# A change to a kernel

A Trainium2 kernel in Tile for eight cores. Each change is traced through the code before it is run; then its result is given, and at the end why.

## The inputs

From the reference program:

~~~python
D_MODEL = 1024
BATCH = 1
SEQ = 256
DEPTH = 1
DEC_BATCH = 1
DEC_SEQ = 1024
PAST_LEN = 128
GRID_W = 64
GLA_HEADS = 4
GLA_DK = 128
GLA_DV = 256
GLA_RANK = 16
GLA_GATE_NORM = 16.0
GLA_CHUNK = 64
GLA_QK = GLA_HEADS * GLA_DK
GLA_V = GLA_HEADS * GLA_DV
ATT_HEADS = 8
ATT_KV_HEADS = 2
ATT_HD = 128
ATT_Q = ATT_HEADS * ATT_HD
ATT_KV = ATT_KV_HEADS * ATT_HD
ROPE_THETA = 10000.0
Q_BLOCK = 128
N_EXPERTS = 16
CAPACITY_FACTOR = 2
EXPERT_FF = 2048
EPS = 1e-6
IN_SPLITS = (GLA_QK, GLA_QK, GLA_V, GLA_V, GLA_RANK, GLA_RANK, ATT_Q, ATT_KV, ATT_KV, D_MODEL, D_MODEL)
D_IN = GLA_QK * 2 + GLA_V * 2 + GLA_RANK * 2 + ATT_Q + ATT_KV * 2 + D_MODEL * 2
kernel_name = 'hybrid_gla_gqa_ec_encoder'
_drawn_inputs = setup_float32
def setup_float32(seed: int = 0) -> dict:
    key = jax.random.key(0)
    ks = jax.random.split(key, 24)
    L = DEPTH
    def nrm(k, shape, scale):
        return jax.random.normal(k, shape, jnp.float32) * scale
    return {
        'x_prompt': nrm(ks[0], (BATCH, SEQ, D_MODEL), 1.0),
        'x_sample': nrm(ks[1], (DEC_BATCH, DEC_SEQ, D_MODEL), 1.0),
        'norm_mix': 1.0 + nrm(ks[2], (L, D_MODEL), 0.02),
        'w_in': nrm(ks[3], (L, D_MODEL, D_IN), D_MODEL ** -0.5),
        'w_gk_f': nrm(ks[4], (L, GLA_RANK, GLA_QK), GLA_RANK ** -0.5),
        'b_gk_f': nrm(ks[5], (L, GLA_QK), 0.1),
        'w_gk_b': nrm(ks[6], (L, GLA_RANK, GLA_QK), GLA_RANK ** -0.5),
        'b_gk_b': nrm(ks[7], (L, GLA_QK), 0.1),
        'gla_norm': 1.0 + nrm(ks[8], (L, GLA_DV), 0.02),
        'q_norm': 1.0 + nrm(ks[9], (L, ATT_HD), 0.02),
        'k_norm': 1.0 + nrm(ks[10], (L, ATT_HD), 0.02),
        'w_o_gla': nrm(ks[11], (L, GLA_V, D_MODEL), GLA_V ** -0.5),
        'w_o_att': nrm(ks[12], (L, ATT_Q, D_MODEL), ATT_Q ** -0.5),
        'w_out': nrm(ks[13], (L, D_MODEL, D_MODEL), D_MODEL ** -0.5),
        'norm_ffn': 1.0 + nrm(ks[14], (L, D_MODEL), 0.02),
        'w_router': nrm(ks[15], (L, D_MODEL, N_EXPERTS), D_MODEL ** -0.5),
        'w_e_gate': nrm(ks[16], (L, N_EXPERTS, D_MODEL, EXPERT_FF), D_MODEL ** -0.5),
        'w_e_up': nrm(ks[17], (L, N_EXPERTS, D_MODEL, EXPERT_FF), D_MODEL ** -0.5),
        'w_e_down': nrm(ks[18], (L, N_EXPERTS, EXPERT_FF, D_MODEL), EXPERT_FF ** -0.5),
    }
def setup_float32(seed=0):
    import zlib
    import numpy as np
    out = dict(_drawn_inputs(seed))
    spreads = {}
    factors = {'norm_mix': 3.031,
     'b_gk_f': 3.864,
     'b_gk_b': 3.975,
     'gla_norm': 5.108,
     'q_norm': 8.0,
     'k_norm': 8.0,
     'norm_ffn': 3.506}
    for name, (base, spread) in spreads.items():
        noise = np.random.default_rng([zlib.crc32(name.encode()), seed]).standard_normal(out[name].shape)
        drawn = base * np.exp(spread * noise) if base else spread * noise
        out[name] = __import__('jax').numpy.asarray(drawn.astype(out[name].dtype))
    for name, factor in factors.items():
        out[name] = (out[name] * factor).astype(out[name].dtype)
    return out
def setup_inputs():
    return {k: jnp.asarray(v).astype(jnp.bfloat16) for k, v in setup_float32(0).items()}
~~~

## The kernel

This version passes the check below. Parts that the changes do not touch are left out, as marked.

~~~python
from contextlib import ExitStack
import numpy as np
import concourse.bass as bass
from concourse import mybir
F32 = mybir.dt.float32
F16 = mybir.dt.float16
BF16 = mybir.dt.bfloat16
I16 = mybir.dt.int16
ALU = mybir.AluOpType
ACT = mybir.ActivationFunctionType
AX = mybir.AxisListType
G8 = [list(range(8))]
EPS = 1e-6
NT = 10
NCMP = 5
T = 1280
GQ, GK, GV, GG, RF, AQ, AK, AV, ZA = 0, 512, 1024, 2048, 3072, 3104, 4128, 4384, 4640
def input_shard_spec():
    e = ("core_a", "core_b", "hbm")
    return {
        "w_e_gate": (None, e, None, None),
        "w_e_up": (None, e, None, None),
        "w_e_down": (None, e, None, None),
    }
def _tables():
    t = np.arange(1024)
    inv = 10000.0 ** (-np.arange(0, 64, 2, dtype=np.float32) / np.float32(64))
    ang = np.concatenate([(t // 64)[:, None] * inv, (t % 64)[:, None] * inv], axis=-1).astype(np.float32)
    sgn = np.stack([-np.sin(ang), np.sin(ang)], -1).reshape(1024, 128)
    cs = np.stack([np.repeat(np.cos(ang), 2, axis=-1), sgn], 1).reshape(8, 128, 2, 128).transpose(1, 0, 2, 3)
    j = np.arange(128)[:, None]
    i = np.arange(128)[None, :]
    same = (j // 64) == (i // 64)
    masks = np.stack([(same & (i >= j)), (same & (i <= j)), (j < i)], 1).astype(np.int16)
    return np.ascontiguousarray(cs.astype(np.float16)), np.ascontiguousarray(masks)
def kernel(tc, ins, outs):
    nc = tc.nc
    V, S, PE, PL, SY = nc.vector, nc.scalar, nc.tensor, nc.gpsimd, nc.sync
    es = ExitStack()
    pid = nc.partition_id()
    kvr = pid // 4
    gr = pid % 4
    cs_np, masks_np = _tables()
    cs_d = nc.inline_tensor(cs_np, name="rope_tab")
    masks_d = nc.inline_tensor(masks_np, name="mask_tab")
    id16_d = nc.inline_tensor(np.eye(128, dtype=np.float16), name="id16_tab")
    id32_d = nc.inline_tensor(np.eye(128, dtype=np.float32), name="id32_tab")
    iota_d = nc.inline_tensor(np.tile(np.arange(128, dtype=np.float16)[None], (128, 1)), name="iota_tab")
    cm_np = np.ones((128, T), np.float16)
    cm_np[:, 0::64] = 0
    cm_d = nc.inline_tensor(cm_np, name="chunk_tab")
    p_ = np.arange(128)[:, None]
    r_ = np.arange(8)[None, :]
    sidx = (r_ % 4) * 256 + 2 * p_ + r_ // 4
    pidx = (r_ % 4) * 64 + (r_ // 4) * 32 + p_ % 32
    key_np = np.stack([f(i) for i in (sidx, pidx) for f in (lambda i: 1.0 - i * 2.0 ** -23, lambda i: (2048 - i) * 2.0 ** -120)], 2).astype(np.float32)
    key_d = nc.inline_tensor(key_np, name="key_tab")
    sh_np = np.zeros((32, 224), np.float32)
    sh_np[np.arange(32), 96 + np.arange(32)] = 1.0
    sh_d = nc.inline_tensor(sh_np, name="shift_tab")
    cp = es.enter_context(tc.sbuf_pool(name="persist", bufs=1))
    wp = es.enter_context(tc.sbuf_pool(name="stream", bufs=6))
    id16 = cp.tile([128, 128], F16, name="id16")
    id32 = cp.tile([128, 128], F32, name="id32")
    iota = cp.tile([128, 128], F16, name="iota")
    masks = cp.tile([128, 3, 128], I16, name="masks")
    ones_bf = cp.tile([128, 128], BF16, name="ones_bf")
    S.preload_act_table_set("natural_log_exp_and_others")
    epst = cp.tile([128, 1], F32, name="epst")
    ones16 = cp.tile([128, 1], F16, name="ones16")
    nm = cp.tile([128, 8], BF16, name="nm")
    nff = cp.tile([128, 8], BF16, name="nff")
    gn = cp.tile([128, 2], BF16, name="gn")
    gn32 = cp.tile([128, 2], F32, name="gn32")
    bgk = cp.tile([128, 2], BF16, name="bgk")
    nbgk = cp.tile([128, 2], F32, name="nbgk")
    mbgk = cp.tile([128, 2], F32, name="mbgk")
    qkn = cp.tile([128, 256], BF16, name="qkn")
    wrt = cp.tile([128, 8, 16], BF16, name="wrt")
    wrs = cp.tile([128, 8, 16], F16, name="wrs")
    xo = cp.tile([128, 1024], BF16, name="xo")
    xop = cp.tile([32, 1024], BF16, name="xop")
    battn = cp.tile([128, 8, 160], F16, name="battn")
    x1T = cp.tile([128, 8, 160], F16, name="x1T")
    h2 = cp.tile([128, 1024], F16, name="h2")
    h2p = cp.tile([32, 1024], F16, name="h2p")
    shz = cp.tile([32, 224], F32, name="shz")
    ones32 = cp.tile([32, 128], F32, name="ones32")
    half16 = cp.tile([128, 1], F16, name="half16")
    zero18 = cp.tile([128, 18], F16, name="zero18")
    crank = cp.tile([128, 8], F32, name="crank")
    kc = cp.tile([128, 4], F32, name="kc")
    affa = cp.tile([128, 2, 16], F32, name="affa")
    asend = cp.tile([128, 8, 4], F32, name="asend")
    arecv = cp.tile([128, 8, 4], F32, name="arecv")
    aff, affp = affa[:, 0, :], affa[:32, 1, :]
    PL.memset(epst[:], EPS)
    PL.memset(ones_bf[:], 1.0)
    SY.dma_start(out=id16[:], in_=id16_d[:, :])
    ea = ExitStack()
    ap2 = ea.enter_context(tc.sbuf_pool(name="a2", bufs=1))
    ep1 = ExitStack()
    ap1 = ep1.enter_context(tc.sbuf_pool(name="a1", bufs=1))
    ps = ea.enter_context(tc.psum_pool(name="psa", bufs=2))
    def after(later, first):
        tc.add_manual_dep(later.ins, first.ins.name, mybir.DependencyInfo(mybir.DependencyClass.NoSync, mybir.DependencyReason.DATA), reason="queue order")
    def rsqrt(o, a, n, np_):
        i = S.activation(out=o, in_=a, func=ACT.Ln, scale=1.0 / n, bias=epst[:np_, :])
        S.activation(out=o, in_=o, func=ACT.Exp, scale=-0.5)
        return i
    def mmt(shape, dt=F32, name="mm"):
        return ps.tile(shape, dt, tag="mm", bufs=2, name=name)
    def tpt(shape, dt=F16, name="tp"):
        return ps.tile(shape, dt, tag="tp", bufs=2, name=name)
    def bgt(shape, dt=F32, name="bg"):
        return ps.tile(shape, dt, tag="bg", bufs=2, name=name)
    xs, xp = ins["x_sample"], ins["x_prompt"]
    win = ins["w_in"][0].rearrange("(k p) c -> p k c", p=128)
    w1 = ap1.tile([128, 8, 512], BF16, name="w1")
    w2 = ap1.tile([128, 8, 256], BF16, name="w2")
    wr_ = ap1.tile([128, 8, 32], BF16, name="wr_")
    csA = ap1.tile([128, 2, 2, 128], F16, name="csA")
    csB = ap1.tile([128, 6, 2, 128], F16, name="csB")
    cmk = ap2.tile([128, 512], F16, name="cmk")
    wgk = ap2.tile([32, 2, 128], BF16, name="wgk")
    hh = (pid // 2) * 128
    hTs = ap1.tile([128, 8, 8, 128], F16, name="hTs")
    hTp = ap1.tile([128, 8, 8, 32], F16, name="hTp")
    hms = ap1.tile([128, 8, 128], F16, name="hms")
    hmp = ap1.tile([128, 8, 32], F16, name="hmp")
    rown = ap1.tile([32, 160], F16, name="rown")
    rall = ap2.tile([32, 8, 160], F16, name="rall")
    hoT = ap2.tile([128, 8, 160], F16, name="hoT")
    xc = ap1.tile([128, 1024], BF16, name="xc")
    xcp = ap1.tile([32, 1024], BF16, name="xcp")
    TO = [8, 9, 0, 1, 2, 3, 4, 5, 6, 7]
    def load_w1(i):
        off = (AQ + pid * 128, AK + kvr * 128, AV + kvr * 128, GV + pid * 128)[i]
        SY.dma_start(out=w1[:, :, i * 128:(i + 1) * 128], in_=win[:, :, bass.ds(off, 128)])
    SY.dma_start(out=xcp[:], in_=xp[0, bass.ds(pid * 32, 32), :])
    SY.dma_start(out=xc[:], in_=xs[0, bass.ds(pid * 128, 128), :])
    S.dma_start(out=nm[:], in_=ins["norm_mix"][0].rearrange("(k p) -> p k", p=128))
    SY.dma_start(out=wr_[:], in_=win[:, :, RF:RF + 32])
    for i in range(4):
        load_w1(i)
    SY.dma_start(out=csA[:], in_=cs_d[:, 0:2])
    qk_b = lambda n: ins[n][0:1, :].broadcast_to([128, 128])
    PL.dma_start(out=qkn[:, 0:128], in_=qk_b("q_norm"))
    PL.dma_start(out=qkn[:, 128:256], in_=qk_b("k_norm"))
    PL.memset(wgk[:], 0.0)
    for key, x_ap, np_, dst in (("p", xcp, 32, hmp), ("s", xc, 128, hms)):
        junk = ap1.tile([128, 1024], BF16, tag="junk", bufs=1, name="junk")
        st = ap1.tile([128, 2], F32, tag="st", bufs=2, name="st")
        S.activation(out=junk[:np_], in_=x_ap[:], func=ACT.Square, accum_out=st[:np_, 0:1])
        rsqrt(st[:np_, 1:2], st[:np_, 0:1], 1024, np_)
        h = ap1.tile([128, 1024], F16, tag="h", bufs=2, name="h")
        V.tensor_scalar(out=h[:np_], in0=x_ap[:], scalar1=st[:np_, 1:2], scalar2=None, op0=ALU.mult)
        tp = tpt([128, 8, 128])
        for k in range(8):
            PE.transpose(tp[:, k, :np_], h[:np_, k * 128:(k + 1) * 128], id16[:np_, :np_])
        V.tensor_tensor(out=dst[:], in0=tp[:, :, :np_], in1=nm[:].unsqueeze(2).broadcast_to([128, 8, np_]), op=ALU.mult)
    pr = mmt([128, 512])
    for k in range(8):
        PE.matmul(pr[:32, 0:128], lhsT=wr_[:, k, :], rhs=hms[:, k, :], start=(k == 0), stop=(k == 7))
    for k in range(8):
        PE.matmul(pr[:32, 128:160], lhsT=wr_[:, k, :], rhs=hmp[:, k, :], start=(k == 0), stop=(k == 7))
    S.activation(out=rown[:], in_=pr[:32, 0:160], func=ACT.Copy, scale=-1.0)
    with tc.collective(replica_groups=G8, shared_outs=[hTp[:], hTs[:], rall[:]], sems=3) as cc:
        incp = cc.remote_dma_broadcast_einops(hTp[:].rearrange("p r k t -> p r (k t)"), hmp[:].rearrange("p k t -> p (k t)"), remote_sem=cc.sems[0], repeat="R p f -> S p R f")
        incs = cc.remote_dma_broadcast_einops(hTs[:].rearrange("p r k t -> p r (k t)"), hms[:].rearrange("p k t -> p (k t)"), remote_sem=cc.sems[1], repeat="R p f -> S p R f")
        cc.wait_inc(cc.sems[0], incp, acquire=[hTp[:]])
        incr = cc.remote_dma_broadcast_einops(rall[:], rown[:], remote_sem=cc.sems[2], repeat="R p f -> S p R f")
        cc.wait_inc(cc.sems[1], incs, acquire=[hTs[:]])
        cc.wait_inc(cc.sems[2], incr, acquire=[rall[:]])
    hTq = ap1.tile([128, 2, 8, 128], F16, name="hTq")
    qv = lambda u: (hTq[:, u].rearrange("p k (r t) -> p r k t", r=4), hTp[:, u * 4:u * 4 + 4])
    V.tensor_copy(out=qv(0)[0], in_=qv(0)[1])
    S.activation(out=qv(1)[0], in_=qv(1)[1], func=ACT.Copy)
    queue = [None]
    def late(out, in_):
        d = SY.dma_start(out=out, in_=in_)
        if queue[0] is not None:
            after(d, queue[0])
        queue[0] = d
# ... lines 185 to 189 left out
    late(masks[:], masks_d[:, :, :])
    PL.dma_start(out=wgk[0:16, 0, :], in_=ins["w_gk_f"][0][:, bass.ds(hh, 128)])
    PL.dma_start(out=wgk[16:32, 1, :], in_=ins["w_gk_b"][0][:, bass.ds(hh, 128)])
    PL.dma_start(out=bgk[:, 0:1], in_=ins["b_gk_f"][0, bass.ds(hh, 128)].rearrange("(p o) -> p o", o=1))
    PL.dma_start(out=bgk[:, 1:2], in_=ins["b_gk_b"][0, bass.ds(hh, 128)].rearrange("(p o) -> p o", o=1))
    PL.memset(ones16[:], 1.0)
    PL.memset(half16[:], 0.5)
    PL.memset(ones32[:], 1.0)
    PL.memset(zero18[:], 0.0)
    PL.memset(crank[:, 0:NCMP], 64.0 * (8 - NCMP))
    PL.memset(crank[:, NCMP:8], 64.0 * (8 - NCMP) - 0.5)
    def stream(src):
        w = wp.tile([128, 8, 512], BF16, tag="w8", name="w8")
        late(w[:], src)
        return w
# ... lines 205 to 211 left out
    late(iota[:], iota_d[:, :])
    late(kc[:], key_d[:, bass.ds(pid, 1), :].rearrange("p a b -> p (a b)"))
    late(shz[:], sh_d[:, :])
    kview = lambda n: ins[n][0].rearrange("(k p) c -> p k c", p=128)
# ... lines 216 to 218 left out
    rsq = ap2.tile([128, 10], F32, name="rsq")
    vv = ap2.tile([128, 10, 256], F16, name="vv")
    qkT = ap2.tile([128, 2, T], F16, name="qkT")
    qT, kT = qkT[:, 0, :], qkT[:, 1, :]
    gqT = ap2.tile([128, T], F16, name="gqT")
    gkT = ap2.tile([128, T], F16, name="gkT")
# ... lines 225 to 227 left out
    def pA(t):
        p = pst[t] = mmt([128, 512])
        for k in range(8):
            PE.matmul(p[:], lhsT=hTs[:, t, k, :] if t < 8 else hTq[:, t - 8, k, :], rhs=w1[:, k, :], start=(k == 0), stop=(k == 7))
    def pB(t):
        p = pst[t]
        G = ap1.tile([128, 256], F16, tag="G32", bufs=2, name="G32")
        jk = ap1.tile([128, 256], BF16, tag="jk", bufs=1, name="jk")
        st = ap1.tile([128, 4], F32, tag="st4", bufs=3, name="st4")
        S.activation(out=jk[:, 0:128], in_=p[:, 0:128], func=ACT.Square, accum_out=st[:, 0:1])
        S.activation(out=jk[:, 128:256], in_=p[:, 128:256], func=ACT.Square, accum_out=st[:, 1:2])
        rsqrt(st[:, 2:4], st[:, 0:2], 128, 128)
        S.activation(out=vv[:, t, :], in_=p[:, 256:512], func=ACT.Copy)
# ... lines 241 to 245 left out
        A = ap1.tile([128, 2, 128], F16, tag="ropeA", bufs=2, name="ropeA")
        B = ap1.tile([128, 2, 128], F16, tag="ropeB", bufs=2, name="ropeB")
        Y = ap1.tile([128, 2, 128], F16, tag="ropeY", bufs=2, name="ropeY")
        g3_ = G[:].rearrange("p (a i) -> p a i", a=2)
        sw = G[:].rearrange("p (a i w) -> p a i w", a=2, w=2)[:, :, :, ::-1]
        PL.tensor_tensor(out=B[:].rearrange("p a (i w) -> p a i w", w=2), in0=sw, in1=tab[:, 1, :].rearrange("p (i w) -> p i w", w=2).unsqueeze(1).broadcast_to([128, 2, 64, 2]), op=ALU.mult)
        V.tensor_tensor(out=A[:], in0=g3_, in1=tab[:, 0, :].unsqueeze(1).broadcast_to([128, 2, 128]), op=ALU.mult)
        lastv[0] = V.tensor_tensor(out=Y[:], in0=A[:], in1=B[:], op=ALU.add)
        ropeY[t] = Y
    def rope_T(t):
        tp = tpt([128, 2, 128])
        for a in range(2):
            PE.transpose(tp[:, a, :], ropeY[t][:, a, :], id16[:])
        S.activation(out=qkT[:, :, t * 128:(t + 1) * 128], in_=tp[:], func=ACT.Copy)
    def proj_cols(c0, n):
        pb = bgt([128, 2, 512])
        for u, (wt, dst, sc) in enumerate(((w2[:, :, 128:256], gkT, 1.0), (w2[:, :, 0:128], gqT, 128.0 ** -0.5))):
            for k in range(8):
                rhs = hTs[:, c0 // 128:c0 // 128 + 4, k, :] if c0 < 1024 else hTp[:, :, k, :]
                PE.matmul(pb[:, u, :n].rearrange("p (a b) -> p a b", b=rhs.shape[-1]), lhsT=wt[:, k, :], rhs=rhs, start=(k == 0), stop=(k == 7))
            S.activation(out=dst[:, c0:c0 + n], in_=pb[:, u, :n], func=ACT.Copy, scale=sc)
    qs = [ap2.tile([128, T], F16, tag="q16", bufs=2, name="q16") for _ in range(2)]
    khT = [ap2.tile([128, 10, 128], F16, tag="khm", bufs=2, name="khm") for _ in range(2)]
    Pm = [ap2.tile([128, 10, 128], F16, tag="Pm", bufs=2, name="Pm") for _ in range(2)]
    kh = [ap2.tile([128, 20], F32, tag="dT", bufs=2, name="dT") for _ in range(2)]
    for d in range(2):
        PL.memset(Pm[d][:], 0.0)
    gst = {}
    def gtmp(tag, dt=F32):
        return ap2.tile([128, 512], dt, tag=tag, bufs=1, name=tag)
    segs = [(0, 512), (512, 512), (1024, 256)]
    def g1(s_):
        c0, n = segs[s_]
        pb = bgt([128, 2, 512])
        for d in range(2):
            rhs = rall[:, s_ * 4:s_ * 4 + 4, 0:128] if s_ < 2 else rall[:, :, 128:160]
            PE.matmul(pb[:, d, :n].rearrange("p (a b) -> p a b", b=rhs.shape[-1]), lhsT=wgk[:, d, :], rhs=rhs, start=True, stop=True)
        for d in range(2):
# ... lines 284 to 288 left out
            S.activation(out=u[:, :n], in_=u[:, :n], func=ACT.Ln, bias=1.0)
            gst[s_, d] = [u, sp_]
    def g2(s_, d):
        c0, n = segs[s_]
        u, sp_ = gst[s_, d]
        V.tensor_tensor(out=sp_[:, :n], in0=sp_[:, :n], in1=u[:, :n], op=ALU.max)
        b = u
# ... lines 296 to 301 left out
        S.activation(out=n_[:, :n], in_=b[:, :n], func=ACT.Exp, scale=1.0 / 16)
        S.activation(out=e[:, :n], in_=b[:, :n], func=ACT.Exp, scale=-1.0 / 16)
        gst[s_, d] = [e, n_]
    def g3(s_, d):
        c0, n = segs[s_]
        e, n_ = gst[s_, d]
        nb = n // 64
        dT = kh[d][:, c0 // 64:c0 // 64 + nb]
        V.tensor_tensor(out=n_[:, :n], in0=n_[:, :n], in1=gkT[:, c0:c0 + n], op=ALU.mult)
        V.tensor_copy(out=dT, in_=e[:, :n].rearrange("p (c i) -> p c i", i=64)[:, :, 63 if d == 0 else 0])
        V.tensor_tensor(out=e[:, :n], in0=e[:, :n], in1=gqT[:, c0:c0 + n], op=ALU.mult)
        PL.tensor_copy(out=qs[d][:, c0:c0 + n], in_=e[:, :n])
        kh_ = gtmp("g_k%d" % d, F16)
        V.tensor_tensor(out=kh_[:, :n].rearrange("p (c i) -> p c i", i=64), in0=n_[:, :n].rearrange("p (c i) -> p c i", i=64),
                        in1=dT.unsqueeze(2).broadcast_to([128, nb, 64]), op=ALU.mult)
        gst[s_, d] = [e, n_, kh_]
    def g4(s_):
        c0, n = segs[s_]
        t0, nt = c0 // 128, n // 128
        pb = bgt([128, 2, 4, 128])
        for d in range(2):
            e, n_, kh_ = gst[s_, d]
            for t in range(nt):
                cs_ = slice(t * 128, (t + 1) * 128)
# ... lines 326 to 331 left out
    ET = mybir.EngineType
    ms = ExitStack()
    otp = ap2.tile([128, 2, 128], F16, name="otp")
    agp = ap2.tile([128, 8 * 256 + 256], F16, name="agp")
    ast = {}
    def a1_pe(n):
        sample = n < 8
        kb, c0 = (8, 0) if sample else (2, 1024)
        nk = kb * 128
        sp = bgt([128, 1024])
        for c in range(0, nk, 512):
            w = min(512, nk - c)
            PE.matmul(sp[:, c:c + w], lhsT=qT[:, n * 128:(n + 1) * 128], rhs=kT[:, c0 + c:c0 + c + w], start=True, stop=True)
        st = ap2.tile([128, 4], F32, tag="ast", bufs=3, name="ast")
        Pt = ap2.tile([128, 1024], F16, tag="Pt", bufs=2, name="Pt")
        ast[n] = [kb, c0, nk, st, Pt, sp]
    def a1_dve(n):
        kb, c0, nk, st, Pt, sp = ast[n]
        V.reduce_max(out=st[:, 0:1], in_=sp[:, :nk], axis=AX.X)
        V.scalar_tensor_tensor(out=st[:, 1:2], in0=st[:, 0:1], scalar=-1.0, in1=rsq[:, n:n + 1], op0=ALU.mult, op1=ALU.mult)
    def a1_act(n):
        kb, c0, nk, st, Pt, sp = ast[n]
        S.activation(out=Pt[:, :nk], in_=sp[:, :nk], func=ACT.Exp, bias=st[:, 1:2], scale=rsq[:, n:n + 1], accum_out=st[:, 2:3])
    def a2_dve(n):
        kb, c0, nk, st, Pt, sp = ast[n]
        V.reciprocal(out=st[:, 3:4], in_=st[:, 2:3])
        D = ap2.tile([128, 128], F16, tag="rdiag", bufs=2, name="rdiag")
        V.tensor_scalar(out=D[:], in0=id16[:], scalar1=st[:, 3:4], scalar2=None, op0=ALU.mult)
        ast[n].append(D)
    def a2_pe(n):
        kb, Pt, D = ast[n][0], ast[n][4], ast[n][6]
        PT = ap2.tile([128, 8, 128], F16, tag="PT", bufs=2, name="PT")
        for k0 in range(0, kb, 4):
            kn = min(4, kb - k0)
            tp = tpt([128, 4, 128], F32)
            for k in range(k0, k0 + kn):
                PE.matmul(tp[:, k - k0, :], lhsT=Pt[:, k * 128:(k + 1) * 128], rhs=D[:], start=True, stop=True)
            S.activation(out=PT[:, k0:k0 + kn, :], in_=tp[:, :kn, :], func=ACT.Copy)
        ast[n] += [None, PT]
    def a2_act(n):
        pass
    def a3_pe(n):
        kb, c0, PT = ast[n][0], ast[n][1], ast[n][8]
        o = mmt([128, 512])
        for k in range(kb):
            PE.matmul(o[:, :128], lhsT=vv[:, c0 // 128 + k, 0:128], rhs=PT[:, k, :], start=(k == 0), stop=(k == kb - 1))
        ast[n].append(o)
    def a3_dve(n):
        S.activation(out=battn[:, n, 0:128] if n < 8 else otp[:, n - 8, :], in_=ast[n][9][:, :128], func=ACT.Copy)
    S16 = [ap2.tile([128, 20, 128], F16, tag="S16", bufs=2, name="S16") for _ in range(2)]
# ... lines 382 to 384 left out
    def su(d, q, g0):
        seq = order[d][q]
        if g0 == 0:
            has_state[d][seq[0]] = False
            prev[d] = None
        grp = seq[g0:min(g0 + 8, len(seq) - 1)]
        up = bgt([128, 2, 4, 128])
        slot, cnt = {}, [0, 0]
# ... lines 393 to 397 left out
        for u, c in enumerate(grp):
            nxt, sl = seq[g0 + u + 1], slot[c]
            st = ap2.tile([128, 128], F32, tag="st%d" % d, bufs=2, name="stt")
            if prev[d] is None:
                V.tensor_copy(out=st[:], in_=sl)
            else:
                V.scalar_tensor_tensor(out=st[:], in0=prev[d][:], scalar=kh[d][:, c:c + 1], in1=sl, op0=ALU.mult, op1=ALU.add)
            PL.tensor_copy(out=S16[d][:, nxt, :], in_=st[:])
            prev[d] = st
    def go(ts):
        for t in ts:
# ... lines 409 to 411 left out
            todo = [(d, c) for c in (2 * t, 2 * t + 1) for d in range(2) if has_state[d][c]]
            for i, (d, c) in enumerate(todo):
                hf = c % 2
                PE.matmul(p[:, hf * 64:(hf + 1) * 64], lhsT=S16[d][:, c, :], rhs=qs[d][:, c * 64:(c + 1) * 64], start=False, stop=(i == len(todo) - 1))
            dv = osend[:].rearrange("p (v g) t -> p v g t", v=2)
            if t < 8:
# ... lines 418 to 421 left out
    def xchg_o():
        with tc.collective(replica_groups=G8, shared_outs=[orecv[:]], sems=1) as cc:
            inc = cc.remote_dma_broadcast_einops(orecv[:], osend[:], remote_sem=cc.sems[0], rearrange="R p S f -> S p R f")
            cc.wait_inc(cc.sems[0], inc, acquire=[orecv[:]])
    def xchg_p():
        with tc.collective(replica_groups=G8, shared_outs=[agp[:]], sems=1) as cc:
            inc = cc.remote_dma_broadcast_einops(agp[:, 0:2048].rearrange("p (r f) -> p r f", r=8), otp[:].rearrange("p a b -> p (a b)"),
                                                 remote_sem=cc.sems[0], repeat="R p f -> S p R f")
            cc.wait_inc(cc.sems[0], inc, acquire=[agp[:]])
    def unpack_p():
        for kv in range(2):
            sv = agp[:, bass.ds(gr * 256 + kvr * 64 + kv * 1024, 256)].rearrange("p (n i w) -> p n i w", n=2, w=2)
            dv = battn[:].rearrange("p (w v n) t -> p w v n t", w=2, v=2)
            for w in range(2):
                V.tensor_copy(out=dv[:, w, kv, :, 128:160], in_=sv[:, :, 0:32, w])
    def zg(g):
# ... lines 438 to 446 left out
        e = ap3.tile([128, 9, 160], F32, tag="sge", bufs=1, name="sge")[:, :b - a, :]
        S.activation(out=e, in_=zraw[:, a:b, :], func=ACT.Exp, scale=-1.0)
        S.activation(out=e, in_=e, func=ACT.Ln, bias=1.0)
        S.activation(out=sig[:, a:b, :], in_=e, func=ACT.Exp, scale=-1.0)
    def both(f, *a):
        f(*a, 0)
        f(*a, 1)
    for i, t in enumerate(TO):
        if i == 2:
            proj_cols(*segs[2])
# ... lines 457 to 508 left out
    osend = ap3.tile([128, 8, 160], F16, name="osend")
    sig = ap3.tile([128, 24, 160], F16, name="sig")
    zs = sig[:, 8:24, :]
    gs = ap3.tile([128, 8, 160], F16, name="gs")
    zraw = ap3.tile([128, 24, 160], F16, name="zraw")
    orecv = ap3.tile([128, 8, 160], F16, name="orecv")
    xoT = ap3.tile([128, 8, 160], F16, name="xoT")
    after(V.tensor_copy(out=gn32[:], in_=gn[:]), lastv[0])
    wrsop = V.tensor_tensor(out=wrs[:], in0=wrt[:], in1=nff[:].unsqueeze(2).broadcast_to([128, 8, 16]), op=ALU.mult)
    after(wrsop, lastv[0])
    def xo_T(w):
        pb = bgt([128, 8, 128])
        np_, t0, src = ((128, 0, xo), (32, 128, xop))[w]
        for k in range(8):
            PE.matmul(pb[:, k, :np_], lhsT=src[:, k * 128:(k + 1) * 128], rhs=id16[:np_, :np_], start=True, stop=True)
        S.activation(out=xoT[:, :, t0:t0 + np_], in_=pb[:, :, :np_], func=ACT.Copy)
# ... lines 525 to 534 left out
    ZG = {0: (0,), 1: (1, 2), 2: (3, 4), 3: (5, 6), 4: (7,)}
    for i in range(10):
        if i < len(pieces):
            pieces[i]()
        if i < 8:
# ... lines 540 to 560 left out
    sq = ap4.tile([128, 8, 160], BF16, name="sq")
    S.activation(out=sq[:], in_=orecv[:], func=ACT.Square)
    oa = ap4.tile([128, 4, 2, 160], F16, name="oa")
    rs = ap4.tile([128, 4, 160], F16, name="rs")
    og = orecv[:].rearrange("p (h f) t -> p h f t", f=2)
    V.tensor_tensor(out=orecv[:], in0=orecv[:], in1=gs[:], op=ALU.mult)
    for hq in range(2):
# ... lines 568 to 571 left out
        r32 = ap4.tile([128, 2, 160], F32, tag="r32", bufs=2, name="r32")
        S.activation(out=r32[:], in_=p[:], func=ACT.Ln, scale=1.0 / 256, bias=epst[:])
        S.activation(out=rs[:, hq * 2:hq * 2 + 2, :], in_=r32[:], func=ACT.Exp, scale=-0.5)
        for hf in range(2):
            V.tensor_tensor(out=oa[:, hq * 2:hq * 2 + 2, hf, :], in0=og[:, hq * 2:hq * 2 + 2, hf, :], in1=rs[:, hq * 2:hq * 2 + 2, :], op=ALU.mult)
    mT = ap4.tile([128, 8, 160], F16, name="mT")
    tbs = ap4.tile([128, 8, 160], F32, name="tbs")
    def outproj(p, w, mt, rhs, last=True):
        for k in range(8):
            m = PE.matmul(p, lhsT=w[mt // 4][:, k, (mt % 4) * 128:(mt % 4 + 1) * 128], rhs=rhs(k), start=(k == 0), stop=(last and k == 7))
            if w is woa and mt == 3 and k == 0:
                after(m, rsmm)
    for mts in ((0, 1, 2, 3, 4, 5), (6, 7)):
        pb = bgt([128, 2, 512])
        for mt in mts:
            outproj(pb[:, (mt % 6) // 3, (mt % 3) * 160:(mt % 3 + 1) * 160], woa, mt, lambda k: battn[:, k, :])
        for hb in range((len(mts) + 2) // 3):
            sub = mts[hb * 3:hb * 3 + 3]
            V.tensor_tensor(out=tbs[:, sub[0]:sub[0] + len(sub), :], in0=zs[:, 8 + sub[0]:8 + sub[0] + len(sub), :],
                            in1=pb[:, hb, :len(sub) * 160].rearrange("p (u t) -> p u t", t=160), op=ALU.mult)
    for mt0 in (0, 3, 6):
        nn = min(3, 8 - mt0)
        pa = mmt([128, 3, 160])
        for u in range(nn):
            outproj(pa[:, u, :], wog, mt0 + u, lambda k: oa[:, k // 2, k % 2, :])
        ta = ap4.tile([128, 3, 160], F32, tag="ta", bufs=2, name="ta")
        V.tensor_tensor(out=ta[:, :nn, :], in0=zs[:, mt0:mt0 + nn, :], in1=pa[:, :nn, :], op=ALU.mult)
        V.tensor_tensor(out=mT[:, mt0:mt0 + nn, :], in0=ta[:, :nn, :], in1=tbs[:, mt0:mt0 + nn, :], op=ALU.add)
    sqT = ap4.tile([128, 8, 160], BF16, name="sqT")
# ... lines 601 to 608 left out
        S.activation(out=sqT[:, mt0:mt0 + nn, :], in_=x1T[:, mt0:mt0 + nn, :], func=ACT.Square)
# ... lines 610 to 615 left out
    s4 = ap4.tile([128, 5, 2], F32, name="s4")
# ... lines 617 to 641 left out
    bp = eb.enter_context(tc.sbuf_pool(name="b1", bufs=1))
    pb_ = eb.enter_context(tc.psum_pool(name="psb", bufs=2))
    def pt(shape, dt=F32, tag="g", bufs=2):
        return pb_.tile(shape, dt, tag=tag, bufs=bufs, name="pb_" + tag)
    with tc.collective(replica_groups=G8, shared_outs=[arecv[:]], sems=1) as cc:
        inc = cc.remote_dma_broadcast_einops(arecv[:], asend[:], remote_sem=cc.sems[0], rearrange="R p S f -> S p R f")
        cc.wait_inc(cc.sems[0], inc, acquire=[arecv[:]])
    H = bp.tile([128, 8, 1024], F16, tag="H", bufs=2, name="H")
    Hp = bp.tile([32, 8, 1024], F16, tag="Hp", bufs=1, name="Hp")
    def gather(dst, src, dstp, srcp):
        with tc.collective(replica_groups=G8, shared_outs=[dst[:], dstp[:]], sems=1) as cc:
            inc = cc.remote_dma_broadcast_einops(dst[:], src[:], remote_sem=cc.sems[0], repeat="R p f -> S p R f")
            inc += cc.remote_dma_broadcast_einops(dstp[:], srcp[:], remote_sem=cc.sems[0], repeat="R p f -> S p R f")
            cc.wait_inc(cc.sems[0], inc, acquire=[dst[:], dstp[:]])
    with tc.collective(replica_groups=G8, shared_outs=[H[:], Hp[:]], sems=2) as cc:
        incp = cc.remote_dma_broadcast_einops(Hp[:], h2p[:], remote_sem=cc.sems[0], repeat="R p f -> S p R f")
        inch = cc.remote_dma_broadcast_einops(H[:], h2[:], remote_sem=cc.sems[1], repeat="R p f -> S p R f")
        cc.wait_inc(cc.sems[0], incp, acquire=[Hp[:]])
        cc.wait_inc(cc.sems[1], inch, acquire=[H[:]])
    def pack(dst, src):
        for q in range(4):
            SY.dma_start(out=dst[q * 32:(q + 1) * 32, :, :], in_=src[:].rearrange("p (b q) f -> p q b f", q=4)[:, q])
    Hq = bp.tile([128, 2, 1024], F16, tag="Hq", bufs=1, name="Hq")
# ... lines 665 to 667 left out
    def load_now(view, shape, hold=None):
        i = nload[0]
        nload[0] += 1
        if i % 10 >= 6:
            w = bp.tile([128, 8, 512], BF16, tag="w8b", bufs=4, name="w8b")
        else:
            w = wp.tile([128, 8, 512], BF16, tag="w8", name="w8")
        if hold is not None:
            PL.tensor_copy(out=w[0:1, 0, 0:1], in_=hold)
        w = w[:].rearrange("p a b -> p (a b)").rearrange("p (k f) -> p k f", k=shape)
        SY.dma_start(out=w, in_=view)
        return w
    def load(view, shape):
        return pre.pop(0) if pre else load_now(view, shape)
    def in_views(j, c):
        for n in ("w_e_gate", "w_e_up"):
            yield ins[n][0, j].rearrange("(k p) f -> p k f", p=128)[:, :, c * 512:(c + 1) * 512], 8
    def out_view(j, c):
        return ins["w_e_down"][0, j].rearrange("(k p) d -> p k d", p=128)[:, :, c * 256:(c + 1) * 256], 16
    for c in range(4):
        for n, (v, k) in enumerate(in_views(0, c)):
            pre.append(load_now(v, k, hold=None if 2 * c + n < 4 else H[0:1, 0, 0:1]))
    for c in range(2):
        pre.append(load_now(*out_view(0, c), hold=H[0:1, 0, 0:1]))
    rank = bp.tile([128, 8, 4], F32, name="rank")
    PL.memset(rank[:], 0.0)
    rkp = bp.tile([128, 2, 2], F32, name="rkp")
    xeT = []
    kp = bp.tile([128, 2, 2], F32, name="kp")
    RBp = bp.tile([128, 2, 256], F32, name="RBp")
    def row_bcast(j):
        rb = [pt([128, 512], tag="u") for _ in range(2)] if j == 0 else None
        if j:
            ro = pt([128, 1024], tag="o", bufs=1)
            rb = [ro[:, 0:512], ro[:, 512:1024]]
        for hb in range(2):
            for u in range(4):
                PE.matmul(rb[hb][:, u * 128:(u + 1) * 128], lhsT=arecv[:, hb * 4 + u, j:j + 1].broadcast_to([128, 128]), rhs=id32[:], start=True, stop=True)
        return rb
    def row_copy(rb):
        RB = bp.tile([128, 1024], F32, tag="RB", bufs=2, name="RB")
        S.activation(out=RB[:, 0:512], in_=rb[0][:], func=ACT.Copy)
        V.tensor_copy(out=RB[:, 512:1024], in_=rb[1][:])
        return RB
    def row_bcast_p():
        Dp = bp.tile([32, 2, 8, 32], F32, name="Dp")
        V.tensor_tensor(out=Dp[:], in0=arecv[:32, :, 2:4].rearrange("p r j -> p j r").unsqueeze(3).broadcast_to([32, 2, 8, 32]),
                        in1=id32[:32, :32].unsqueeze(1).unsqueeze(1).broadcast_to([32, 2, 8, 32]), op=ALU.mult)
        rbp = pt([128, 2, 256], tag="t", bufs=2)
        PE.matmul(rbp[:].rearrange("p a b -> p (a b)"), lhsT=ones32[:], rhs=Dp[:].rearrange("p j r i -> p (j r i)"), start=True, stop=True)
        kpp = pt([128, 512], tag="t", bufs=2)
        for q in range(4):
            PE.matmul(kpp[:, 0:4].rearrange("p (b j) -> p b j", j=2), lhsT=shz[:, 96 - 32 * q:224 - 32 * q],
                      rhs=arecv[:32].rearrange("p (b q) f -> p q b f", q=4)[:, q, :, 2:4], start=(q == 0), stop=(q == 3))
        V.tensor_copy(out=kp[:].rearrange("p b j -> p (b j)"), in_=kpp[:, 0:4])
        S.activation(out=RBp[:], in_=rbp[:], func=ACT.Copy)
    scratch = bp.tile([128, 8, 1024], F16, tag="H", bufs=2, name="scratch")
    def route(j):
        nv = NCMP if j == 0 else 8
        RB = row_copy(row_bcast(j))
        rs_ = pt([128, 8], tag="g" if j == 0 else "t")
        rp_ = pt([128, 10], tag="g" if j == 0 else "t")
        PE.matmul(rs_[:], lhsT=id16[:], rhs=zero18[:, 0:8], start=True, stop=False)
        for n, r in enumerate((5, 0, 1, 6, 2, 3, 7, 4)):
            C = scratch[:, n, :]
            if r < nv:
                V.tensor_scalar(out=C, in0=RB[:], scalar1=arecv[:, r, j:j + 1], scalar2=None, op0=ALU.is_lt)
            else:
                S.activation(out=C, in_=RB[:], func=ACT.Sign, scale=-1.0, bias=arecv[:, r, j:j + 1])
            for t in range(8):
                PE.matmul(rs_[:, t:t + 1], lhsT=C[:, t * 128:(t + 1) * 128], rhs=(ones16 if r < nv else half16)[:], start=False, stop=(n == 7 and t == 7))
        if j == 0:
            V.tensor_tensor(out=rank[:, :, 0], in0=rs_[:], in1=crank[:], op=ALU.add)
        else:
            V.tensor_copy(out=rank[:, :, 1], in_=rs_[:])
        OT = bp.tile([128, 8, 128], F16, tag="OT", bufs=1, name="OT")
        OTp = bp.tile([128, 2, 32], F16, tag="OTp", bufs=2, name="OTp")
        for r in range(8):
            V.tensor_scalar(out=OT[:, r, :], in0=iota[:], scalar1=rank[:, r, j:j + 1], scalar2=None, op0=ALU.is_equal)
        if j == 0:
            row_bcast_p()
        PE.matmul(rp_[:], lhsT=id16[:], rhs=zero18[:, 0:10], start=True, stop=False)
        for b in range(2):
            Cp = bp.tile([128, 256], F16, tag="Cp", bufs=2, name="Cp")
            V.tensor_scalar(out=Cp[:], in0=RBp[:, j, :], scalar1=kp[:, b, j:j + 1], scalar2=None, op0=ALU.is_lt)
            for r in range(8):
                PE.matmul(rp_[:32, 2 + r:3 + r], lhsT=Cp[:, r * 32:(r + 1) * 32], rhs=ones16[:], start=False, stop=False)
            for t in range(2):
                PE.matmul(rp_[:, t:t + 1], lhsT=Cp[:, t * 128:(t + 1) * 128], rhs=ones16[:], start=False, stop=(b == 1 and t == 1))
        V.tensor_copy(out=rkp[:, :, j], in_=rp_[:, 0:2])
        V.tensor_copy(out=rank[:32, :, 2 + j], in_=rp_[:32, 2:10])
        for b in range(2):
            V.tensor_scalar(out=OTp[:, b, :], in0=iota[:, :32], scalar1=rkp[:, b, j:j + 1], scalar2=None, op0=ALU.is_equal)
        xe = bp.tile([128, 8, 160], F16, tag="xeT", bufs=2, name="xeT")
        for d0 in (0, 3, 6):
            nd = min(3, 8 - d0)
            p = pt([128, 3, 160], tag="g" if j == 0 else "t")
            for u in range(nd):
                ds_ = slice((d0 + u) * 128, (d0 + u + 1) * 128)
                for r in range(8):
                    PE.matmul(p[:, u, 0:128], lhsT=H[:, r, ds_], rhs=OT[:, r, :], start=(r == 0), stop=(r == 7))
            for u in range(nd):
                ds_ = slice((d0 + u) * 128, (d0 + u + 1) * 128)
                for b in range(2):
                    PE.matmul(p[:, u, 128:160], lhsT=Hq[:, b, ds_], rhs=OTp[:, b, :], start=(b == 0), stop=(b == 1))
            V.tensor_tensor(out=xe[:, d0:d0 + nd, :], in0=p[:, :nd, :], in1=nff[:, d0:d0 + nd].unsqueeze(2).broadcast_to([128, nd, 160]), op=ALU.mult)
        xeT.append(xe)
    def combine_weights():
        rrecv = bp.tile([128, 8, 4], F32, name="rrecv")
        with tc.collective(replica_groups=G8, shared_outs=[rrecv[:]], sems=1) as cc:
            inc = cc.remote_dma_broadcast_einops(rrecv[:], rank[:], remote_sem=cc.sems[0], rearrange="R p S f -> S p R f")
            cc.wait_inc(cc.sems[0], inc, acquire=[rrecv[:]])
        Sg = bp.tile([128, 16, 128], F16, name="Sg")
        Sgp = bp.tile([32, 8, 32], F16, name="Sgp")
        Sgq = bp.tile([128, 2, 32], F16, name="Sgq")
        for e0 in range(0, 16, 8):
            tp = pt([128, 8, 128], F16, tag="t")
            for u in range(8):
                e = e0 + u
                gt = bp.tile([128, 128], F16, tag="gt", bufs=3, name="gt")
                V.tensor_scalar(out=gt[:], in0=iota[:], scalar1=rrecv[:, e // 2, e % 2:e % 2 + 1], scalar2=aff[:, e:e + 1], op0=ALU.is_equal, op1=ALU.mult)
                PE.transpose(tp[:, u, :], gt[:], id16[:])
            V.tensor_copy(out=Sg[:, e0:e0 + 8, :], in_=tp[:])
        tp = pt([128, 8, 128], F16, tag="t")
        tpf = tp[:].rearrange("p a b -> p (a b)")
        for b in range(2):
            gq = bp.tile([32, 128], F16, tag="gq", bufs=2, name="gq")
            for q in range(4):
                e = (b * 4 + q) * 2
                V.tensor_scalar(out=gq[:, q * 32:(q + 1) * 32], in0=iota[:32, :32], scalar1=rrecv[:32, e // 2, 2:3], scalar2=affp[:, e:e + 1], op0=ALU.is_equal, op1=ALU.mult)
            PE.transpose(tpf[:, b * 32:(b + 1) * 32], gq[:], id16[:32, :32])
        for r in range(8):
            gt = bp.tile([32, 32], F16, tag="gtp", bufs=3, name="gtp")
            V.tensor_scalar(out=gt[:], in0=iota[:32, :32], scalar1=rrecv[:32, r, 3:4], scalar2=affp[:, 2 * r + 1:2 * r + 2], op0=ALU.is_equal, op1=ALU.mult)
            PE.transpose(tpf[:32, 64 + r * 32:96 + r * 32], gt[:], id16[:32, :32])
        V.tensor_copy(out=Sgq[:], in_=tpf[:, 0:64].rearrange("p (b t) -> p b t", t=32))
        V.tensor_copy(out=Sgp[:], in_=tpf[:32, 64:320].rearrange("p (e t) -> p e t", t=32))
        return Sg, Sgp, Sgq
    x1 = bp.tile([128, 1024], F32, name="x1")
    x1p = bp.tile([32, 1024], F32, name="x1p")
    res = bp.tile([128, 1024], BF16, name="res")
    resp = bp.tile([32, 1024], BF16, name="resp")
    groups = ((128, 0, x1, res), (32, 1, x1p, resp))
    def ffn_in(j, hid, cs):
        for c in cs:
            wg, wu = [load(v, k) for v, k in in_views(j, c)]
            for f0, nf in ((0, 3), (3, 1)):
                pg = pt([128, 3, 160], tag="g")
                pu = pt([128, 3, 160], tag="u")
                for (w, p) in ((wg, pg), (wu, pu)):
                    for u in range(nf):
                        for k in range(8):
                            PE.matmul(p[:, u, :], lhsT=w[:, k, (f0 + u) * 128:(f0 + u + 1) * 128], rhs=xeT[j][:, k, :], start=(k == 0), stop=(k == 7))
                sl = bp.tile([128, 3, 160], F32, tag="sl", bufs=2, name="sl")
                S.activation(out=sl[:, :nf, :], in_=pg[:, :nf, :], func=ACT.Silu)
                V.tensor_tensor(out=hid[:, c * 4 + f0:c * 4 + f0 + nf, :], in0=sl[:, :nf, :], in1=pu[:, :nf, :], op=ALU.mult)
    def ffn_out(j, hid, c, yb, ybp):
        wd = load(*out_view(j, c))
        p = pt([128, 3, 160], tag="g")
        for u in range(2):
            for k in range(16):
                PE.matmul(p[:, u, :], lhsT=wd[:, k, u * 128:(u + 1) * 128], rhs=hid[:, k, :], start=(k == 0), stop=(k == 15))
        yT = bp.tile([128, 2, 160], F16, tag="yT", bufs=2, name="yT")
        S.activation(out=yT[:], in_=p[:, :2, :], func=ACT.Copy)
        tp = pt([128, 8, 128], F16, tag="t")
        for u in range(2):
            PE.transpose(tp[:, u, :], yT[:, u, 0:128], id16[:])
            PE.transpose(tp[:32, 2 + u, :], yT[:, u, 128:160], id16[:])
        V.tensor_copy(out=yb[:, c * 256:(c + 1) * 256], in_=tp[:, 0:2, :].rearrange("p a b -> p (a b)"))
        V.tensor_copy(out=ybp[:, c * 256:(c + 1) * 256], in_=tp[:32, 2:4, :].rearrange("p a b -> p (a b)"))
    hid = [bp.tile([128, 16, 160], F16, tag="hid", bufs=1, name="hid") for _ in range(2)]
    yb = [bp.tile([128, 1024], F16, tag="yb", bufs=1, name="yb") for _ in range(2)]
    ybp = [bp.tile([32, 1024], F16, tag="ybp", bufs=1, name="ybp") for _ in range(2)]
    route(0)
    ffn_in(0, hid[0], range(1))
    route(1)
    Sg, Sgp, Sgq = combine_weights()
    ffn_in(0, hid[0], range(1, 4))
    for c in range(4):
        ffn_out(0, hid[0], c, yb[0], ybp[0])
    Y0 = bp.tile([128, 8, 1024], F16, tag="H", bufs=2, name="Y0")
    Y0p = bp.tile([32, 8, 1024], F16, tag="Hp", bufs=1, name="Y0p")
    gather(Y0, yb[0], Y0p, ybp[0])
    Y0q = bp.tile([128, 2, 1024], F16, tag="Hq", bufs=1, name="Y0q")
    pack(Y0q, Y0p)
    ffn_in(1, hid[1], range(3))
    for (np_, w, x_, dst) in groups:
        p = pt([128, 1024], tag="o", bufs=1)
        for c in range(2):
            cs_ = slice(c * 512, (c + 1) * 512)
            if w == 0:
                for r in range(8):
                    PE.matmul(p[:, cs_], lhsT=Sg[:, 2 * r, :], rhs=Y0[:, r, cs_], start=(r == 0), stop=False)
            else:
                for b in range(2):
                    PE.matmul(p[:32, cs_], lhsT=Sgq[:, b, :], rhs=Y0q[:, b, cs_], start=(b == 0), stop=False)
            for k in range(c * 4, c * 4 + 4):
                PE.matmul(p[:np_, k * 128:(k + 1) * 128], lhsT=x1T[:, k, w * 128:w * 128 + np_], rhs=id16[:], start=False, stop=(k == c * 4 + 3))
        V.tensor_copy(out=x_[:], in_=p[:np_])
    ffn_in(1, hid[1], range(3, 4))
    Y1 = bp.tile([128, 4, 8, 256], F16, tag="H", bufs=2, name="Y1")
    Y1p = bp.tile([32, 4, 8, 256], F16, tag="Hp", bufs=1, name="Y1p")
    O = bp.tile([128, 4, 8, 256], BF16, tag="H", bufs=2, name="O")
    Op = {}
    def combine(cs):
        for c in cs:
            cs_ = slice(c * 256, (c + 1) * 256)
            p = pt([128, 512], tag="u")
            for (np_, w, x_, dst) in groups:
                Y = (Y1, Y1p)[w]
                for r in range(8):
                    PE.matmul(p[:np_, w * 256:(w + 1) * 256], lhsT=Sgp[:, r, :] if w else Sg[:, 2 * r + 1, :], rhs=Y[:, c, r, :], start=(r == 0), stop=(r == 7))
                V.tensor_tensor(out=dst[:, cs_], in0=p[:np_, w * 256:(w + 1) * 256], in1=x_[:, cs_], op=ALU.add)
    def gather2(ycs, ocs):
        pairs = []
        for c in ycs:
            cs_ = slice(c * 256, (c + 1) * 256)
            pairs += [(Y1[:, c], yb[1][:, cs_]), (Y1p[:, c], ybp[1][:, cs_])]
        ny = len(pairs)
        if ocs:
            opair = bp.tile([32, 2, 8, 256], BF16, tag="w8b", bufs=4, name="Op")
            for u, c in enumerate(ocs):
                Op[c] = opair[:, u]
        for c in ocs:
            cs_ = slice(c * 256, (c + 1) * 256)
            pairs += [(O[:, c], res[:, cs_]), (Op[c], resp[:, cs_])]
        parts = [q for q in (pairs[:ny], pairs[ny:]) if q]
        with tc.collective(replica_groups=G8, shared_outs=[d for d, _ in pairs], sems=len(parts)) as cc:
            incs = []
            for sem, q in zip(cc.sems, parts):
                inc = 0
                for d, s_ in q:
                    inc += cc.remote_dma_broadcast_einops(d, s_, remote_sem=sem, repeat="R p f -> S p R f")
                incs.append(inc)
            for sem, q, inc in zip(cc.sems, parts, incs):
                cc.wait_inc(sem, inc, acquire=[d for d, _ in q])
    def store(c):
        cs_ = slice(c * 256, (c + 1) * 256)
        for kv in range(2):
            SY.dma_start(out=outs[1][0].rearrange("(g p kv) d -> kv p g d", g=4, kv=2)[kv][:, :, cs_], in_=O[:, c, kv * 4:kv * 4 + 4, :])
            S.dma_start(out=outs[0][0].rearrange("(g kv i) d -> kv i g d", g=4, kv=2)[kv][:, :, cs_], in_=Op[c][:, kv * 4:kv * 4 + 4, :])
    ffn_out(1, hid[1], 0, yb[1], ybp[1])
    ffn_out(1, hid[1], 1, yb[1], ybp[1])
    gather2((0, 1), ())
    ffn_out(1, hid[1], 2, yb[1], ybp[1])
    ffn_out(1, hid[1], 3, yb[1], ybp[1])
    combine((0, 1))
    gather2((2, 3), (0, 1))
    store(0)
    store(1)
    combine((2, 3))
    gather2((), (2, 3))
    store(2)
    store(3)
    eb.close()
    es.close()
~~~

## The check

Each version is built for the chip and then run in the instruction-level simulator with its race detector on. The run must end, and the outputs must be finite and agree with the reference within bounds. A version can fail by a data race, a semaphore race, a deadlock, NaN or inf, wrong values, a read of memory that it has not written, or a refusal by the build. The simulator fills memory that was never written with NaN and refuses most reads of bytes that still belong to an earlier tile. Tile gives a tile its slot at its first write; tiles of one tag take their slots in the order in which the code first writes them, while other ready work may be reordered; a deadlock over slots is found when the kernel is built.

## Change 1, to the kernel above

~~~diff
--- before.py
+++ after.py
@@ -2,6 +2,8 @@
 import numpy as np
 import concourse.bass as bass
 from concourse import mybir
+from concourse.libnrt import PhysicalAddress
+from concourse.replica_groups import get_dma_mask_from_physical, logical_to_physical_core_id
 F32 = mybir.dt.float32
 F16 = mybir.dt.float16
 BF16 = mybir.dt.bfloat16
@@ -891,16 +893,23 @@
         for c in ocs:
             cs_ = slice(c * 256, (c + 1) * 256)
             pairs += [(O[:, c], res[:, cs_]), (Op[c], resp[:, cs_])]
-        parts = [q for q in (pairs[:ny], pairs[ny:]) if q]
-        with tc.collective(replica_groups=G8, shared_outs=[d for d, _ in pairs], sems=len(parts)) as cc:
-            incs = []
-            for sem, q in zip(cc.sems, parts):
-                inc = 0
-                for d, s_ in q:
-                    inc += cc.remote_dma_broadcast_einops(d, s_, remote_sem=sem, repeat="R p f -> S p R f")
-                incs.append(inc)
-            for sem, q, inc in zip(cc.sems, parts, incs):
-                cc.wait_inc(sem, inc, acquire=[d for d, _ in q])
+        with tc.collective(replica_groups=G8, shared_outs=[d for d, _ in pairs], sems=(ny > 0) + (len(pairs) > ny)) as cc:
+            inc = 0
+            for d, s_ in pairs[:ny]:
+                inc += cc.remote_dma_broadcast_einops(d, s_, remote_sem=cc.sems[0], repeat="R p f -> S p R f")
+            if ocs:
+                for arm in tc.SwitchCoreId([ET.Pool]):
+                    me = arm.logical % 8
+                    to = logical_to_physical_core_id(arm.logical - me, arm.node_id_4)
+                    pa = PhysicalAddress.from_phys(to, node_id=arm.node_id_4)
+                    for d, s_ in pairs[ny:]:
+                        cc.remote_dma(d[:, me, :], s_, remote_sem=cc.sems[-1], pid=pa.pnc, routing_id=pa.rid,
+                                      dma_engine_mask=get_dma_mask_from_physical(arm.pa.phys, to))
+                    if me == 0:
+                        total = sum(get_dma_mask_from_physical(logical_to_physical_core_id(arm.logical + r, arm.node_id_4), to).bit_count() for r in range(8))
+                        cc.wait_inc(cc.sems[-1], total * (len(pairs) - ny), acquire=[d for d, _ in pairs[ny:]])
+            if ny:
+                cc.wait_inc(cc.sems[0], inc, acquire=[d for d, _ in pairs[:ny]])
     def store(c):
         cs_ = slice(c * 256, (c + 1) * 256)
         for kv in range(2):
~~~

### Trace

1. The diff in order.
   - Hunk 1 imports `PhysicalAddress`, `get_dma_mask_from_physical` and `logical_to_physical_core_id`. It touches no buffer.
   - Hunk 2 rewrites the collective body of `gather2`. The Y pairs keep `remote_dma_broadcast_einops` on `cc.sems[0]`.
   - The O pairs become one `cc.remote_dma` per pair to one core, inside `tc.SwitchCoreId([ET.Pool])`, on `cc.sems[-1]`.
   - The O wait moves under `if me == 0`. The Y wait moves to the end.
   - Buffers touched: `O` (tag "H", bufs 2), `Op` (tag "w8b", bufs 4), `Y1`, `Y1p`, `yb[1]`, `ybp[1]`, `res`, `resp`. No tag, shape or PSUM bank changes.

2. Names and counts. `ET = mybir.EngineType` stands before the attention functions, in the enclosing `kernel` scope, so the name resolves. The semaphore count is `(ny > 0) + (len(pairs) > ny)`.
   - `gather2((0, 1), ())`: 4 pairs, ny = 4, so 1 + 0 = 1 semaphore; `ocs` is empty and the switch is skipped.
   - `gather2((2, 3), (0, 1))`: 8 pairs, ny = 4, so 2 semaphores; `sems[0]` serves Y and `sems[-1]` is `sems[1]`, for O.
   - `gather2((), (2, 3))`: 4 pairs, ny = 0, so 1 semaphore; `sems[-1]` is `sems[0]`, and the loop over `pairs[:0]` sends nothing on it.

   No Y increment can therefore meet an O wait; the split is the same as the removed `parts` list gave.

3. Shapes of the new sends. `O[:, c]` is [128, 8, 256], so `d[:, me, :]` is [128, 256]; `res[:, cs_]` is [128, 256]. `Op[c]` is [32, 8, 256], its slice is [32, 256], and `resp[:, cs_]` matches. For me = 0, 3 and 7 the slices are disjoint blocks of 256 columns, 512 bytes each. The eight senders fill all eight rows of the receiver's tile without overlap. All operands are BF16 in SBUF, which DMA may reach.

4. The receiver's count. Is the wait reachable? Each sender uses the mask from its own physical core to `to`. On core 0, `total` sums `bit_count()` of the masks from cores 0 to 7 to the same `to`, times `len(pairs) - ny` = 4 sends per sender. With `me == 0`, `arm.logical + r` covers the whole group, core 0 included, and core 0 also sends to itself in its arm. The sender and receiver formulas agree if one engine in the mask posts one increment. The Trainium skill's DMA page says each participating engine posts a +1 after its data; how `remote_dma` pads the count is not printed. No disagreement appears in the printed lines.

5. Order on Pool within the second call. Core 0 issues the Y broadcasts, then its O sends, then waits for O, then waits for Y. Core 3 issues Y, then O, then waits only for Y. No core needs core 0's wait to finish before it can send. Core 0's O wait is met by sends that precede any `wait_inc` of this call on the peers. No cycle of waits is visible.

6. Sources. Could `res` or `resp` be overwritten while a send reads it? `combine((0, 1))` writes columns 0 to 511, and `combine((2, 3))` writes columns 512 to 1023. Each column block is written once and before its send. Nothing writes them afterwards, so the sources stay intact.

7. Who receives. For arms 0 to 7, `to = logical_to_physical_core_id(arm.logical - me, ...)`. For logical 0 that is core 0; for logical 5, me = 5, it is 5 - 5 = 0; for logical 7 it is again 0. Every send lands on logical core 0. The removed line sent every pair with `repeat="R p f -> S p R f"` to all eight cores. After the change nothing writes `O` or `Op` in the SBUF of cores 1 to 7.

8. Who reads. `store(0)` to `store(3)` are unchanged and stand outside any core switch:
   `SY.dma_start(out=outs[1][0]...[:, :, cs_], in_=O[:, c, kv * 4:kv * 4 + 4, :])` and
   `S.dma_start(out=outs[0][0]..., in_=Op[c][:, kv * 4:kv * 4 + 4, :])`.
   They run on all eight cores. On core 5, `store(0)` with kv = 0 reads `O[:, 0, 0:4, :]`, which is 4 × 256 BF16 per partition, none of it delivered there.

9. What those bytes hold on core 5. Tag "H" has two slots and five tiles in code order: `H`, `scratch`, `Y0`, `Y1`, `O`. Each is 16 KiB per partition, as 8 × 1024 two-byte elements. `H` and `scratch` fill the two slots, and `Y0` and `Y1` follow on releases. `O` then takes a slot one of the earlier tiles occupied, presumably `Y0`'s, as `Y1` is still being read by `combine`. The bytes were written as F16 data of that tile. `Op` takes a "w8b" slot that held expert weights. Both reads on core 5 thus meet an earlier tile's contents, never data of `O` or `Op`.

10. Is there another writer or wait that closes this? `shared_outs=[d for d, _ in pairs]` names the destinations for the collective but moves no data. The `acquire` list for O sits only in the arm with me == 0. The Y wait acquires `pairs[:ny]` only. No memset of `O` or `opair` is printed, and the code from `O`'s creation to the end is complete. The question stays open on core 0 alone in the good sense: there the wait precedes the store.

11. Consequence for the outputs. If the reads were let through, cores 1 to 7 would store stale F16 bits reinterpreted as BF16 into their outputs, while core 0's would be right. Which cores' outputs are compared is not shown. The reads themselves happen regardless of that, and the check refuses most reads of bytes belonging to an earlier tile.

12. Weighing. Semaphore numbering, counts, shapes and wait order hold on the printed lines. The certain fault is the unguarded `store` on cores 1 to 7, reading `O` and `Op` that were delivered to core 0 only. It occurs on every schedule and is met at the read, before any value comparison. Wrong values come second; a pass would require both that those reads are tolerated and that only core 0's outputs count. The forecast is a refused read of another tile's data.

Verdict before the run: it reads memory that it has not written, or goes out of bounds (chance of passing: 24 in 100).

### Result

The version read memory that it had not written, or went out of bounds.

~~~text
concourse.bass_interp.WorkerFailure: Worker process crashed during simulation: 2 (exit code 1), 4 (exit code 1), 5 (exit code 1), 6 (exit code 1), 7 (exit code 1), 8 (exit code 1)
Worker 2 raised RuntimeError: Attempt to read data for sbuf tensor O_3410 (id: 383) accessed memory that's potentially conflicting with
- Y0_3044 (line 850, id: 362)
(The other workers' errors are in this exception's `raised`, and on stderr.)
~~~

## Trying a fix

Steps 7 to 9 found this: worker 2 reads `O_3410` where bytes still belong to `Y0_3044` of line 850. `store` must read `O` and `Op` only on the receiving core; a guard inside `store` mends all four calls. The message prints only worker 2's error.

~~~diff
--- before.py
+++ after.py
@@ -913,7 +913,9 @@
     def store(c):
         cs_ = slice(c * 256, (c + 1) * 256)
-        for kv in range(2):
-            SY.dma_start(out=outs[1][0].rearrange("(g p kv) d -> kv p g d", g=4, kv=2)[kv][:, :, cs_], in_=O[:, c, kv * 4:kv * 4 + 4, :])
-            S.dma_start(out=outs[0][0].rearrange("(g kv i) d -> kv i g d", g=4, kv=2)[kv][:, :, cs_], in_=Op[c][:, kv * 4:kv * 4 + 4, :])
+        for arm in tc.SwitchCoreId([ET.Pool]):
+            if arm.logical % 8 == 0:
+                for kv in range(2):
+                    PL.dma_start(out=outs[1][0].rearrange("(g p kv) d -> kv p g d", g=4, kv=2)[kv][:, :, cs_], in_=O[:, c, kv * 4:kv * 4 + 4, :])
+                    PL.dma_start(out=outs[0][0].rearrange("(g kv i) d -> kv i g d", g=4, kv=2)[kv][:, :, cs_], in_=Op[c][:, kv * 4:kv * 4 + 4, :])
     ffn_out(1, hid[1], 0, yb[1], ybp[1])
     ffn_out(1, hid[1], 1, yb[1], ybp[1])
~~~

Only logical core 0 now reads `O` and `Op`, and its stores follow the join, so they wait for the announced O count. They move to Pool because the switch names only that engine. Pool on core 0 may wait there, but every peer's send of that call precedes it. Remaining risks are the sum in `total`, which this failure did not test, empty arms, and a comparison of outputs on other cores. A pass is somewhat more likely than not. Chance of passing: 66 in 100.

The patched version passed the check.

The pass confirms that stores on core 0 alone suffice for the check and that the count in `total` completes in the simulator. It suggests that the outputs of cores 1 to 7, now unwritten, are not compared. The patch cures the fault, but gives up the `SY` and `S` queues for `PL`. The patched version was not run on a chip.

## Why change 1 failed

The rule comes from the check: most reads of bytes that still belong to an earlier tile are refused, this one among them. Before the change, `repeat="R p f -> S p R f"` filled `O` and `Op` on all eight cores, so `store` could run on each of them. On a chip (not run), the failing version would copy stale bytes to the outputs of cores 1 to 7, while core 0's stay right.

The trace in hindsight. The forecast was right. Steps 7 and 8 decided it: "Every send lands on logical core 0", while the stores run on all eight cores. Step 9's "presumably `Y0`'s" was a guess that the message confirms.

Step 5 is false in "then waits for O, then waits for Y": `wait_inc` only declares the gain and holds no engine by default; the later reads and writes of the acquired buffers wait. Its "waits only for Y" for core 3 misses the join: it pads the other arms up to core 0's total, so a store after the switch waits for that count on cores 1 to 7 too, and gets past it with no data delivered. Its finding of no cycle of waits survives.

Step 4 left the increment counting open; the patched version keeps the same sends and `total` and passes, which settles it for the simulator. Step 11's doubt about which outputs are compared is likely settled too: in the patched version cores 1 to 7 store nothing. Its "stale F16 bits" fits `O` alone: the "w8b" slots under `Op` had held BF16 weights.

To carry over. When a broadcast becomes a send to one core, check every unchanged reader of its destination on the other cores: with no other writer of the tile there, a reader outside the core switch meets whatever the slot held before.
